# A change to a kernel

A Trainium2 kernel in raw Bass. Each change is traced through the code before it is run; then its result is given, and at the end why.

## The inputs

From the reference program:

~~~python
D_MODEL = 1024
BATCH = 1
SEQ = 1024
DEPTH = 1
CHUNK = 64
HEAD_DIM = 64
PLE_DIM = 256
EPS = 1e-6
A_HEADS = 8
A_KV_HEADS = 2
A_GROUP = A_HEADS // A_KV_HEADS
A_WINDOW = 128
A_BAND_CHUNKS = A_WINDOW // CHUNK
A_WIDTH = A_HEADS * HEAD_DIM
A_QKV = (A_HEADS + 2 * A_KV_HEADS) * HEAD_DIM
B_HEADS = 16
B_HEAD_DIM = 64
B_WIDTH = B_HEADS * B_HEAD_DIM
B_GROUPS = 2
B_STATE = 128
B_CONV = 4
B_XBC = B_WIDTH + 2 * B_GROUPS * B_STATE
B_IN = B_WIDTH + B_XBC + B_HEADS
C_HEADS = 8
C_WIDTH = C_HEADS * HEAD_DIM
C_LEFT_CHUNKS = 8
C_BAND_CHUNKS = C_LEFT_CHUNKS + 1
C_REL_FUTURE = CHUNK - 1
C_REL_PAST = 256
C_REL_SIZE = C_REL_FUTURE + C_REL_PAST + 1
C_QKV = 3 * C_WIDTH
MIX_WIDTH = A_WIDTH + B_WIDTH + C_WIDTH
IN_WIDTH = A_QKV + B_IN + C_QKV
PEER_HEADS = 8
PEER_KEYS = 128
PEER_EXPERTS = PEER_KEYS * PEER_KEYS
PEER_KEY_DIM = 256
PEER_TOPK = 16
PEER_TOKEN_BLOCK = 128
kernel_name = "hybrid_stream_swa_ssd_chunkrel_peer"
~~~

The reference program's inputs, by name, type and shape:

~~~text
x: float32 [1, 1024, 1024]
p: float32 [1, 1, 1024, 256]
mix_norm: float32 [1, 1024]
w_in: float32 [1, 1024, 4880]
a_q_norm: float32 [1, 64]
a_k_norm: float32 [1, 64]
a_sinks: float32 [1, 8]
a_out_norm: float32 [1, 512]
b_conv_w: float32 [1, 4, 1536]
b_conv_b: float32 [1, 1536]
b_dt_bias: float32 [1, 16]
b_a_log: float32 [1, 16]
b_d: float32 [1, 16]
b_out_norm: float32 [1, 1024]
c_q_norm: float32 [1, 64]
c_k_norm: float32 [1, 64]
c_rel_bias: float32 [1, 8, 320]
c_out_norm: float32 [1, 512]
w_out: float32 [1, 2048, 1024]
ffn_norm: float32 [1, 1024]
peer_w_query: float32 [1, 1024, 2048]
peer_sub_keys: float32 [1, 8, 2, 128, 128]
peer_u: float32 [1, 16384, 1024]
peer_v: float32 [1, 16384, 1024]
ple_norm: float32 [1, 1024]
ple_w_gate: float32 [1, 1024, 1024]
ple_w_proj: float32 [1, 256, 1024]
~~~

## The kernel

This version passes the check below. Parts that the changes do not touch are left out, as marked.

~~~python
from contextlib import ExitStack
import numpy as np
import concourse.bass as bass
from concourse import mybir
F32 = mybir.dt.float32
U32 = mybir.dt.uint32
ALU = mybir.AluOpType
ACT = mybir.ActivationFunctionType
AX = mybir.AxisListType
P = 128
SEQ, D = 1024, 1024
TILES = SEQ // P
DCH = D // P
# ... lines 14 to 18 left out
B_WIDTH, B_HEADS, B_GROUPS, B_STATE, B_CONV = 1024, 16, 2, 128, 4
# ... lines 20 to 25 left out
PLE = 256
# ... lines 27 to 35 left out
class Core:
    def __init__(self, nc, ctx):
# ... lines 38 to 41 left out
        self.ps = ctx.enter_context(nc.psum_tensor("ps", [P, 8, 512], F32))
        self.wq = ctx.enter_context(nc.sbuf_tensor("wq", [P, 2, DCH, PH // 2 * PKD], F32))
# ... lines 44 to 65 left out
def normalise_input(nc, core, uT, x, gain, sub_keys):
    with ExitStack() as ctx:
        ph = Phase(nc, ctx, "in")
        xn = ph.sb("xn", [P, 2, D])
        gT = ph.sb("gT", [P, DCH])
# ... lines 71 to 93 left out
        def _(act):
            act.wait_ge(consts, 3)
            for t in range(TILES):
# ... lines 97 to 99 left out
                nc.scalar.activation(rstd[:, t:t + 1], rstd[:, t:t + 1], ACT.Sqrt, bias=core.eps[:, 0:1],
                                     scale=1.0 / D).then_inc(rooted, 1)
# ... lines 102 to 105 left out
        def _(dve):
            def normalise(t):
# ... lines 108 to 113 left out
                nc.vector.tensor_scalar(xn[:, t % 2, :], h[:, t, :], rstd[:, t:t + 1], None, ALU.mult).then_inc(xn_full, 1)
            dve.wait_ge(small_in, 16)
            normalise(0)
            for t in range(TILES):
# ... lines 118 to 121 left out
                nc.vector.tensor_tensor(uT[:, :, t * P:(t + 1) * P],
                                        ps[:, 2 * b:2 * b + 2, :].rearrange("p k (c n) -> p (k c) n", n=P),
                                        gT[:].unsqueeze(2).broadcast_to([P, DCH, P]), ALU.mult).then_inc(t_free, 1)
        @block.tensor
        def _(pe):
            pe.wait_ge(consts, 3)
            for t in range(TILES):
# ... lines 129 to 131 left out
                transpose_row(nc, core, ps[:, 2 * (t % 2):2 * (t % 2) + 2, :], xn[:, t % 2, :], DCH).then_inc(t_full, 1)
# ... lines 133 to 144 left out
def transpose_row(nc, core, out, src, n):
    flat = out.rearrange("p k (c n) -> p (k c) n", n=P)
    for c in range(n):
        last = nc.tensor.transpose(flat[:, c, :], src[:, c * P:(c + 1) * P], core.ident[:])
    return last
def attention(nc, core, uT, y, spare, ycol, tag, weights, nq, nkv, ktiles, gains, sinks, rel_bias):
# ... lines 151 to 165 left out
    with ExitStack() as ctx:
        ph = Phase(nc, ctx, tag)
        w = ph.sb("w", [P, DCH, width])
# ... lines 169 to 184 left out
        pT = ph.sb("pT", [P, 2, 4, P])
        w_in_ = [ph.sem(f"w{c}_in") for c in range(0, DCH, 2)]
# ... lines 187 to 203 left out
        def _(sp):
            if rel_bias is not None:
                sp.dma_start(head_row, rel_bias).then_inc(row_in, 16)
            for c in range(0, DCH, 2):
# ... lines 208 to 238 left out
        def _(act):
            def root(t):
                act.wait_ge(sq_free, t + 3)
                part = rstd[:, t * nqk:(t + 1) * nqk]
                nc.scalar.activation(part, part, ACT.Sqrt, bias=core.eps[:, 0:1], scale=1.0 / HD).then_inc(rooted, 1)
            for t in range(TILES):
                act.wait_ge(proj_full, t + 1)
                src = ps[:, 2 * (t % 4):2 * (t % 4) + 2, :].rearrange("p k n -> p (k n)")
                nc.scalar.activation(qk[:, t, :], src[:, 0:nqk * HD], ACT.Copy).then_inc(proj_free, 1)
                act.wait_ge(sq_free, t + 1)
                nc.scalar.activation(sq[:, t % 2, :], src[:, 0:nqk * HD], ACT.Square).then_inc(sq_full, 1)
# ... lines 250 to 254 left out
            def copy_turned(t):
                act.wait_ge(turned, t + 1)
                nc.scalar.activation(qT[0:HD, :], ps[0:HD, bank_q:bank_q + t_banks, :].rearrange("p k n -> p (k n)")[:, 0:nq * P],
                                     ACT.Copy, scale=gain[:, 0:1]).then_inc(qT_full, 1)
                nc.scalar.activation(kT[0:HD, :, bass.ds(t * P + pad, P)],
                                     ps[0:HD, bank_k, 0:nkv * P].rearrange("p (k n) -> p k n", n=P),
                                     ACT.Copy, scale=gain[:, 1:2]).then_inc(kT_full, 1)
# ... lines 262 to 265 left out
            def step(t, par, normalise, scores):
# ... lines 267 to 274 left out
                for u in range(units):
# ... lines 276 to 278 left out
                    nc.scalar.activation(pT[:, n].rearrange("p k n -> p (k n)"), ps[:, bank_p + n, :], ACT.Copy).then_inc(pt_copied, 1)
# ... lines 280 to 282 left out
        def _(dve):
# ... lines 284 to 287 left out
            def extend_rows():
# ... lines 289 to 293 left out
                once.link(nc.vector.tensor_scalar(ext[:, 0:far], head_row[:, REL_SIZE - 1:REL_SIZE].broadcast_to([nq, far]), 1.0, None, ALU.mult))
                nc.vector.tensor_scalar(ext[:, far + REL_SIZE:], head_row[:, 0:1].broadcast_to([nq, pitch - far - REL_SIZE]),
                                        1.0, None, ALU.mult).then_inc(made, 1)
            def make_bias():
                if rel_bias is None:
                    dve.wait_ge(made, 1)
                    once.link(nc.vector.tensor_scalar(bias[:, 1, :], bias[:, 0, :], -1.0, None, ALU.mult))
                    once.link(nc.vector.tensor_tensor(bias[:, 0, :], bias[:, 0, :], bias[:, 1, :], ALU.max))
                    for i in reversed(range(nq)):
                        slope = float(np.float32(2.0 ** (-8.0 * (i + 1) / nq)))
                        once.link(nc.vector.tensor_scalar(bias[:, i, :], bias[:, 0, :], -slope / HD ** -0.5, None, ALU.mult))
                else:
                    dve.wait_ge(bias_in, 16 * nq)
                    flat = bias[:].rearrange("p h k -> p (h k)")
                    once.link(nc.vector.tensor_scalar(flat, flat, HD ** 0.5, None, ALU.mult))
# ... lines 309 to 319 left out
            def normalise_qk(t):
                nc.vector.tensor_tensor(qkn[:].rearrange("p (h d) -> p h d", d=HD),
                                        qk[:, bass.ds(t, 1), :].rearrange("p o (h d) -> p (o h) d", d=HD),
                                        rstd[:, bass.ds(t * nqk, nqk)].unsqueeze(2).broadcast_to([P, nqk, HD]),
                                        ALU.mult).then_inc(qkn_full, 1)
            def read_scores(t, par):
                for i in range(nq):
# ... lines 327 to 329 left out
                    nc.vector.tensor_tensor_reduce(
                        out=logits[:, par, i, :], in0=ps[:, b:b + s_banks, :].rearrange("p k n -> p (k n)")[:, 0:keys],
                        in1=bias[:, i, :], scale=HD ** -0.5, scalar=sink[:, i:i + 1] if sinks is not None else NEG,
                        op0=ALU.add, op1=ALU.max, accum_out=rowmax[:, i:i + 1]).then_inc(s_free, 1)
                dve.wait_ge(s_free, t * nq + (nq + 2))
                nc.vector.tensor_scalar(negmax[:], rowmax[:], -1.0, None, ALU.mult).then_inc(neg_ready, 1)
# ... lines 336 to 360 left out
            def step(t, par, normalise, scores):
# ... lines 362 to 376 left out
                nc.vector.tensor_tensor(
                    y[:, bass.ds(t, 1), ycol:ycol + wq].rearrange("p o (h d) -> p (o h) d", d=HD),
                    ps[:, bank_k, 0:wq].rearrange("p (h d) -> p h d", d=HD),
                    inv[:].unsqueeze(2).broadcast_to([P, nq, HD]), ALU.mult).then_inc(o_free, 1)
            pipeline(dve, begin, step)
        @block.tensor
        def _(pe):
            for t in range(TILES):
# ... lines 385 to 389 left out
                for lo in range(0, width, 512):
                    hi = min(lo + 512, width)
                    for c in range(DCH):
                        if t == 0 and lo == 0 and c % 2 == 0:
                            pe.wait_ge(w_in_[c // 2], 48)
                        last = nc.tensor.matmul(ps[:, b + lo // 512, 0:hi - lo], uT[:, c, t * P:(t + 1) * P],
                                                w[:, c, lo:hi], start=(c == 0), stop=(c == DCH - 1))
# ... lines 397 to 430 left out
            def multiply_unit(t, par, u):
                pe.wait_ge(pt_copied, t * units + (u + 3))
                for j in range(4):
                    i, k = divmod(4 * u + j, ktiles)
                    kv = i * nkv // nq
                    last = nc.tensor.matmul(ps[:, bank_k, i * HD:(i + 1) * HD], pT[:, (par * units + u) % 2, j, :],
# ... lines 437 to 460 left out
def project_out(nc, core, tag, y, nch, gain, w_rows, stream=None, w_query=None):
    with ExitStack() as ctx:
# ... lines 463 to 486 left out
        def _(act):
            with act.Fori(0, TILES // 2) as i:
                for b in range(2):
# ... lines 490 to 494 left out
                    nc.scalar.activation(root, root, ACT.Sqrt, bias=core.eps[:, 0:1], scale=1.0 / (nch * P)).then_inc(rooted, 1)
        @block.vector
        def _(dve):
            def normalise(t, b):
# ... lines 499 to 501 left out
                nc.vector.tensor_scalar(yn[:, b, :], y[:, bass.ds(t, 1), :].rearrange("p o d -> p (o d)"),
                                        rstd[:, bass.ds(t, 1)], None, ALU.mult).then_inc(yn_full, 1)
            def scale(t, b):
                dve.wait_ge(t_full, t + 1)
                nc.vector.tensor_tensor(
                    yT[:, b, :].rearrange("p (c n) -> p c n", n=P),
                    ps[:, 2 * b:2 * b + 2, :].rearrange("p k (c n) -> p (k c) n", n=P)[:, 0:nch, :],
                    gT[:].unsqueeze(2).broadcast_to([P, nch, P]), ALU.mult).then_inc(yT_full, 1)
# ... lines 510 to 518 left out
            scale(0, 0)
            with dve.Fori(0, TILES // 2 - 1) as i:
                for b in range(2):
                    scale(i * 2 + (b + 1), 1 - b)
                    normalise(i * 2 + (b + 2), b)
                    add(i * 2 + b, b)
            scale(TILES - 1, 1)
# ... lines 526 to 568 left out
class ScanTables:
    def __init__(self, nc, ctx):
# ... lines 571 to 579 left out
        self.cs_rows = nc.dram_tensor("b_cs_rows", (HB, P), F32, kind="Internal").ap()
def mixer_b_project(nc, core, uT, z, xbc, tab, io):
# ... lines 582 to 588 left out
    with ExitStack() as ctx:
        ph = Phase(nc, ctx, "bp")
        w = ph.sb("w", [P, 2, DCH, 512])
        wdt = ph.sb("wdt", [P, DCH, B_HEADS])
# ... lines 593 to 599 left out
        first_in = [ph.sem(f"first{c}_in") for c in range(0, DCH, 2)]
# ... lines 601 to 611 left out
        def _(sp):
            for j, col in enumerate(slabs):
# ... lines 614 to 617 left out
                else:
                    for c in range(0, DCH, 2):
# ... lines 620 to 641 left out
        def _(act):
            for u in range(n_z):
# ... lines 644 to 646 left out
                if u == TILES + 1:
                    act.wait_ge(pre, 3)
                    nc.scalar.activation(soft[:, 1, :], soft[:, 1, :], ACT.Exp, scale=-1.0).then_inc(exped, 1)
# ... lines 650 to 670 left out
        def _(dve):
# ... lines 672 to 678 left out
            first.link(nc.vector.scalar_tensor_tensor(soft[:, 1, :], soft[:, 2, :], 2.0, soft[:, 0, :], ALU.mult, ALU.subtract))
            dve.wait_ge(exped, 3)
            first.link(nc.vector.tensor_tensor(tab.dt[:], soft[:, 1, :], soft[:, 2, :], ALU.add))
            first.link(nc.vector.scalar_tensor_tensor(by_tile(dtA[:]), by_tile(tab.dt[:]), -1.0,
                                                      tab.rows[:, 1:2, :].broadcast_to([P, TILES, B_HEADS]), ALU.mult, ALU.mult))
# ... lines 684 to 690 left out
            for j in range(XCH):
# ... lines 692 to 695 left out
                chain.link(nc.vector.tensor_scalar(a, xbc[:, j, 3:], taps[:, j, 3:4], cbias[:, j:j + 1], ALU.mult, ALU.add))
                for k in range(B_CONV - 1):
                    ins = nc.vector.scalar_tensor_tensor(a, xbc[:, j, k:k + SEQ], taps[:, j, k:k + 1], a, ALU.mult, ALU.add)
# ... lines 699 to 702 left out
        def _(pe):
            u = 0
            for j in range(len(slabs)):
                if j:
                    pe.wait_ge(slab_in[j], 16)
                for part in range(8):
                    if u >= 7:
                        pe.wait_ge(unit_copied, u - 6)
                    for c in range(DCH):
# ... lines 712 to 718 left out
                        last = nc.tensor.matmul(ps[:, u % 7, :], lhsT, rhs, start=(c == 0), stop=(c == DCH - 1))
                    last.then_inc(unit_full, 1)
                    u += 1
                if j == 0:
                    pe.wait_ge(small_in, 16 * (2 + B_CONV))
                    for t in range(TILES):
                        for c in range(DCH):
                            last = nc.tensor.matmul(dt_ps[:, t * B_HEADS:(t + 1) * B_HEADS], uT[:, c, t * P:(t + 1) * P], wdt[:, c, :],
                                                    start=(c == 0), stop=(c == DCH - 1))
# ... lines 728 to 734 left out
def mixer_b_scan(nc, core, uT, z, xbc, tab, io):
    XH = B_WIDTH // P
    GH = B_HEADS // B_GROUPS
    with ExitStack() as ctx:
# ... lines 739 to 766 left out
        def _(sp):
            with sp.Fori(0, TILES // 2) as i:
                for b in range(2):
                    sp.wait_ge(seg_full, i * 2 + (b + 1))
                    src = tab.cs_rows[bass.ds((i * 2 + b) * B_HEADS, B_HEADS), :].rearrange("h l -> (h l)")
                    sp.dma_start(bcs[:, b, :], src.partition_broadcast(P)).then_inc(arrived[b], 16)
        @block.gpsimd
        def _(pool):
            def decay_to_end(t, par):
                pool.wait_ge(xdt_full, t + 1)
                nc.gpsimd.tensor_tensor(heads(xend[:, par, :]), heads(xdt[:, par, :]), per_head(of_tile(tab.to_end, t)),
                                        ALU.mult).then_inc(xend_full, 1)
# ... lines 779 to 783 left out
            def step(t, par, ahead, front):
                pool.wait_ge(off_full, t + 1)
                pool.wait_ge(state_full, t + 1)
                nc.gpsimd.tensor_tensor(heads(state[:]), heads(state[:]), per_head(of_tile(tab.whole, t)), ALU.mult).then_inc(faded, 1)
# ... lines 788 to 791 left out
                nc.gpsimd.tensor_tensor(row, yx[:], row, ALU.mult).then_inc(gated, 1)
            pipeline(pool, begin, step)
        @block.scalar
        def _(act):
            def copy_tile(t, par):
                nc.scalar.activation(xs[:, par], xbc[:, :, bass.ds(t * P + 3, P)], ACT.Copy).then_inc(xs_full, 1)
            def decays(t, par):
# ... lines 799 to 801 left out
                for hd in range(B_HEADS):
                    last = nc.scalar.activation(seg[:, par, hd, :], bcs[:, par, hd * P:(hd + 1) * P], ACT.Relu,
                                                bias=tab.cs[:, bass.ds(t * B_HEADS + hd, 1)], scale=-1.0)
                last.then_inc(seg_full, 1)
                act.wait_ge(seg_full, t + 3)
                nc.scalar.activation(seg[:, par], seg[:, par], ACT.Exp, scale=-1.0).then_inc(decay, 1)
# ... lines 808 to 829 left out
        def _(dve):
            def read_x(t, par):
                dve.wait_ge(turned, t + 1)
                nc.vector.tensor_tensor(heads(xdt[:, par, :]), heads(x_ps), per_head(of_tile(tab.dt, t)), ALU.mult).then_inc(xdt_full, 1)
                nc.vector.tensor_tensor(heads(skip[:]), heads(x_ps), per_head(tab.rows[:, 2, :]), ALU.mult).then_inc(x_free, 1)
# ... lines 835 to 839 left out
            def step(t, par, ahead, front):
                dve.wait_ge(off_full, t + 1)
                dve.wait_ge(b_full, t + 1)
                nc.vector.tensor_tensor(heads(yo[:]), heads(off_ps), per_head(of_tile(tab.from_start, t)), ALU.mult).then_inc(yo_full, 1)
                nc.vector.tensor_tensor(cb[:].rearrange("p (g l) -> p g l", l=P), cb_ps[par].rearrange("p (g l) -> p g l", l=P),
                                        tab.tri[:].unsqueeze(1).broadcast_to([P, B_GROUPS, P]), ALU.mult).then_inc(cb_full, 1)
# ... lines 846 to 851 left out
                nc.vector.tensor_tensor(by_group, by_group,
                                        cb[:].rearrange("p (g l) -> p g l", l=P).unsqueeze(2).broadcast_to([P, B_GROUPS, GH, P]),
                                        ALU.mult).then_inc(m_full, 1)
# ... lines 855 to 912 left out
def peer_and_gate(nc, core, hd, out, io):
# ... lines 914 to 917 left out
    with ExitStack() as ctx:
        ph = Phase(nc, ctx, "peer")
        wg = ph.sb("wg", [P, DCH, D])
        wp = ph.sb("wp", [P, PLE // P, D])
        gain_row = ph.sb("gain_row", [P, D])
        gT = ph.sb("gT", [P, DCH])
# ... lines 924 to 927 left out
        h_out = ph.sb("h_out", [P, D])
        un = ph.sb("un", [P, D])
        norm = ph.sb("norm", [P, D])
        uT = ph.sb("uT", [P, DCH, P])
        fT = ph.sb("fT", [P, DCH, P])
        gate = ph.sb("gate", [P, 512])
        ptok = ph.sb("ptok", [P, PLE])
        pT = ph.sb("pT", [P, PLE // P, P])
# ... lines 936 to 938 left out
        top_i = ph.sb("top_i", [P, 2, TOPK], U32)
        top_f = ph.sb("top_f", [P, 2, TOPK])
        rest = ph.sb("rest", [P, 2, PK])
        cand = ph.sb("cand", [P, TOPK, TOPK])
        cand2 = ph.sb("cand2", [P, TOPK * TOPK])
        best = ph.sb("best", [P, TOPK])
        best_i = ph.sb("best_i", [P, TOPK], U32)
        pair_i = ph.sb("pair_i", [P, 2, TOPK], U32)
        pair_f = ph.sb("pair_f", [P, 2 * TOPK])
        hot = ph.sb("hot", [P, 2 * TOPK, TOPK])
        halves = ph.sb("halves", [P, 2, TOPK])
        row_f = ph.sb("row_f", [P, TOPK])
        steps16 = ph.sb("steps16", [P, TOPK])
        idx_all = ph.sb("idx_all", [P, KK], U32)
        gates_all = ph.sb("gates_all", [P, KK])
        idx_u = ph.sb("idx_u", [P, 2, TOPK], U32)
        idx_v = ph.sb("idx_v", [P, 2, TOPK], U32)
        negbest = ph.sb("negbest", [P, 1])
        gexp = ph.sb("gexp", [P, TOPK])
        gsum = ph.sb("gsum", [P, 1])
        dots = ph.sb("dots", [P, 2, TOPK])
        weights = ph.sb("weights", [P, 2, TOPK])
        diag = ph.sb("diag", [P, RING, P])
        stat = ph.sb("stat", [P, 2])
        (held, small_in, wq1_in, wg_in, h_in, p_in,
# ... lines 964 to 976 stand in the diff
        ps, wq, skT = core.ps, core.wq, core.skT
        sum_ps = [ps[:, 2 * b:2 * b + 2, :].rearrange("p k n -> p (k n)") for b in range(2)]
        q_ps, qT_ps, score_ps, misc_ps = (ps[:, b, :] for b in range(4, 8))
        TK = 24
        block = ph.open_block()
        def schedule(eng, begin, group, finish_tail):
            def tile(t, first, last):
                g = t * PH
                two = lambda h: (FIRST + 2 * h, FIRST + 2 * h + 1) if first else None
                group(g, t, 0, v=not first, add=not first, topk=not first, two=two(0))
                group(g + 1, t, 1, v=True, add=not first, topk=not first, finish=not first, two=two(1))
                group(g + 2, t, 2, v=True, topk=not first, finish2=not first, prepare=not last, final_topk=last, two=two(2))
                with eng.Fori(0, 2) as k:
                    for b in range(2):
                        group(g + k * 2 + (3 + b), t, k * 2 + (3 + b), v=True, topk=not last, odd=1 - b)
                group(g + 7, t, 7, v=True, topk=not last)
            begin()
            tile(0, True, False)
            with eng.Fori(1, TILES - 1) as t:
                tile(t, False, False)
            tile(TILES - 1, False, True)
            finish_tail(TILES * PH)
        @block.sync
        def _(sp):
            def load_tile(t):
# ... lines 1002 to 1006 left out
            sp.dma_start(wg[:], io["ple_w_gate"][0].rearrange("(c p) n -> p c n", p=P)).then_inc(wg_in, 16)
            sp.dma_start(wp[:], io["ple_w_proj"][0].rearrange("(c p) n -> p c n", p=P)).then_inc(wg_in, 16)
# ... lines 1009 to 1012 left out
            def fetch_p(t):
                sp.wait_ge(p_copied, t + 1)
                sp.sem_inc(held, 1)
                sp.dma_start(ptok[:], io["p"][0, 0, bass.ds(t * P, P), :]).then_inc(p_in, 16)
            def store(t):
                sp.wait_ge(fin_done, t * 2 + 2)
                sp.sem_inc(held, 1)
                sp.dma_start(out[bass.ds(t * P, P), :], h_out[:]).then_inc(stored, 16)
# ... lines 1021 to 1028 left out
            for half in range(2):
                sp.wait_ge(fin_done, TILES * 2 - 1 + half)
                cols = slice(half * 512, (half + 1) * 512)
                sp.dma_start(out[(TILES - 1) * P:, cols], h_out[:, cols]).then_inc(stored, 16)
            sp.wait_ge(stored, 16 * (TILES + 1))
        @block.gpsimd
        def _(pool):
# ... lines 1036 to 1042 left out
                if s == 0:
                    pool.wait_ge(iv_full, g + 1)
                pool.wait_ge(v_free, g * TOPK + (s + 1))
                pool.sem_inc(held, 1)
                gather(v_ring, s, io["peer_v"][0], idx_v[:, odd, :], v_in)
            def group(g, t, h, v=False, add=True, topk=False, finish=False, prepare=False, odd=None, final_topk=False, two=None, finish2=False):
                odd = h % 2 if odd is None else odd
                pool.wait_ge(iu_full, g + 1)
                for s in range(TOPK):
                    pool.wait_ge(u_free, g * TOPK + (s + 1))
                    pool.sem_inc(held, 1)
                    gather(u_ring, s, io["peer_u"][0], idx_u[:, odd, :], u_in)
                    if v:
                        values(g - 1, s, 1 - odd)
            def tail(g):
                for s in range(TOPK):
                    values(g - 1, s, 1)
            schedule(pool, begin, group, tail)
        @block.scalar
        def _(act):
            def square_and_root(src, at, squared, rooted, n):
                nc.scalar.activation(norm[:], src, ACT.Square, accum_out=stat[:, at:at + 1]).then_inc(squared, 1)
                act.wait_ge(squared, n + 1)
                nc.scalar.activation(stat[:, at:at + 1], stat[:, at:at + 1], ACT.Sqrt, bias=core.eps[:, 0:1],
                                     scale=1.0 / D).then_inc(rooted, 1)
# ... lines 1068 to 1074 stand in the diff
                    act.wait_ge(pre_turned, t * 2 + (half + 1))
                    nc.scalar.activation(uT[:, half * 4:half * 4 + 4, :], misc_ps.rearrange("p (c n) -> p c n", n=P),
                                         ACT.Copy).then_inc(uT_full, 1)
            def q_copy(k):
                act.wait_ge(q_full, k + 1)
                nc.scalar.activation(q[:], q_ps[:, 0:PKD], ACT.Copy).then_inc(q_copied, 1)
            def qT_copy(k):
                act.wait_ge(qT_full, k + 1)
                nc.scalar.activation(qT[:], qT_ps[:, 0:PKD], ACT.Copy).then_inc(qT_copied, 1)
            def gate_exp(k):
                act.wait_ge(best_full, k + 1)
                act.wait_ge(gates_full, k)
                nc.scalar.activation(gexp[:], best[:], ACT.Exp, bias=negbest[:, 0:1], accum_out=gsum[:, 0:1]).then_inc(gexp_full, 1)
            def begin():
                act.sem_inc(p_copied, 1)
                prepare_root(0, begins=True)
                prepare_copy(0)
                for k in range(FIRST):
                    q_copy(k)
                    qT_copy(k)
                    gate_exp(k)
            def diagonal(g, s, odd):
                if s == 0:
                    act.wait_ge(weights_full, g + 1)
                act.wait_ge(v_free, g * TOPK + (s + 1))
                nc.scalar.activation(diag[:, s % RING, :], core.ident[:], ACT.Copy,
                                     scale=weights[:, odd, s:s + 1]).then_inc(diag_full, 1)
            def p_copy(t):
                act.wait_ge(p_turned, t + 1)
                nc.scalar.activation(pT[:], misc_ps[:, 0:PLE].rearrange("p (c n) -> p c n", n=P), ACT.Copy).then_inc(p_copied, 1)
# ... lines 1105 to 1114 stand in the diff
                    if v:
                        diagonal(g - 1, s, 1 - odd)
                    if topk and s == 3:
                        q_copy(g + AHEAD)
                    if topk and s == 5:
                        qT_copy(g + AHEAD)
                    if two and s in (3, 8):
                        q_copy(two[s // 8])
                    if two and s in (5, 10):
                        qT_copy(two[s // 10])
                    if two and s == 11:
                        gate_exp(two[0])
                    if finish and s == 2:
                        p_copy(t - 1)
                        finish_root(t - 1)
                    if (finish and s == 9) or (finish2 and s == 3):
                        gate_half(t - 1, 1 if finish2 else 0)
                    if prepare and s == 6:
                        prepare_root(t + 1)
                    if prepare and s == 13:
                        prepare_copy(t + 1)
                if topk:
                    gate_exp(g + AHEAD)
                if two:
                    gate_exp(two[1])
                act.wait_ge(u_free, g * TOPK + (TOPK + RING))
                nc.scalar.activation(dots[:, odd, :], dots[:, odd, :], ACT.Gelu).then_inc(gelu_full, 1)
# ... lines 1142 to 1151 stand in the diff
            def retrieval(k, slot):
                chain = Chain(dve, topk_link, k * TK)
                def link(ins):
                    chain.link(ins)
                    dve.sem_inc(held, 1)
                def sixteen_best(vals, idx, src, scratch):
                    link(nc.vector.max(vals[:, 0:8], src))
                    link(nc.vector.max_index(idx[:, 0:8], vals[:, 0:8], src))
                    link(nc.vector.match_replace(scratch, vals[:, 0:8], src, -3e38))
                    link(nc.vector.max(vals[:, 8:16], scratch))
                    link(nc.vector.max_index(idx[:, 8:16], vals[:, 8:16], scratch))
                def keys(side):
                    def step():
                        if side == 0:
                            dve.wait_ge(score_full, k + 1)
                            dve.sem_inc(held, 1)
                        sixteen_best(top[:, side, :], top_i[:, side, :], score_ps[:, side * PK:(side + 1) * PK], rest[:, side, :])
                    return step
                def pairs():
                    chain.link(nc.vector.tensor_copy(top_f[:], top_i[:]))
                    chain.link(nc.vector.tensor_tensor(cand[:], top[:, 0, :].unsqueeze(2).broadcast_to([P, TOPK, TOPK]),
                                                       top[:, 1:2, :].broadcast_to([P, TOPK, TOPK]), ALU.add))
                def best_pairs():
                    dve.wait_ge(gexp_full, k)
                    dve.sem_inc(held, 1)
                    sixteen_best(best[:], best_i[:], cand[:].rearrange("p a b -> p (a b)"), cand2[:])
                def unpair():
# ... lines 1179 to 1184 left out
                    chain.link(nc.vector.tensor_tensor(by_side, by_side, top_f[:].unsqueeze(2).broadcast_to([P, 2, TOPK, TOPK]), ALU.mult))
                    chain.link(nc.vector.tensor_reduce(halves[:], by_side, axis=AX.X, op=ALU.add))
                def rows():
                    chain.link(nc.vector.scalar_tensor_tensor(row_f[:], halves[:, 0, :], float(PK), halves[:, 1, :], ALU.mult, ALU.add))
                    nc.vector.tensor_copy(idx_all[:, bass.ds(slot * TOPK, TOPK)], row_f[:]).then_inc(idx_full, 1)
                    assert chain.n == TK, chain.n
                    nc.vector.tensor_scalar(negbest[:], best[:, 0:1], -1.0, None, ALU.mult).then_inc(best_full, 1)
                return keys(0), keys(1), pairs, best_pairs, unpair, rows
            def gates(k, slot):
# ... lines 1194 to 1196 left out
                nc.vector.tensor_scalar(gates_all[:, bass.ds(slot * TOPK, TOPK)], gexp[:], gsum[:, 0:1], None,
                                        ALU.mult).then_inc(gates_full, 1)
            def rstd_of(at, rooted, link, n):
                dve.wait_ge(rooted, n + 1)
                nc.vector.reciprocal(stat[:, at:at + 1], stat[:, at:at + 1]).then_inc(link, 1)
                dve.wait_ge(link, n + 1)
            def prepare(t):
                rstd_of(0, pre_root, pre_link, t)
                nc.vector.scalar_tensor_tensor(norm[:], h_next[:], stat[:, 0:1], gain_row[:], ALU.mult, ALU.mult).then_inc(norm_full, 1)
            def copy_rows(dst, b, slot, full):
                nc.vector.tensor_copy(dst[:, b, :], idx_all[:, bass.ds(slot * TOPK, TOPK)]).then_inc(full, 1)
            def begin():
                dve.sem_inc(u_free, RING)
                dve.sem_inc(sum_read, 2)
                dve.wait_ge(small_in, 32)
                dve.wait_ge(iota_done, 1)
                prepare(0)
                for k in range(FIRST):
                    for step in retrieval(k, k):
                        step()
                    if k == 0:
                        dve.wait_ge(idx_full, 1)
                        copy_rows(idx_u, 0, 0, iu_full)
                        gates(0, 1)
            def weigh(g, slot, odd):
                dve.wait_ge(gelu_full, g + 1)
                dve.wait_ge(gates_full, g + 1)
                nc.vector.tensor_tensor(weights[:, odd, :], dots[:, odd, :], gates_all[:, bass.ds(slot * TOPK, TOPK)],
                                        ALU.mult).then_inc(weights_full, 1)
            def add_sum(g, h, odd):
                dve.wait_ge(v_free, g * TOPK + (TOPK + RING))
                dve.wait_ge(sum_read, g + 2)
                src, dst = (h_next, h_sum) if h == 2 else (h_sum, h_out) if h == 1 else (h_sum, h_sum)
                return nc.vector.tensor_tensor(dst[:], sum_ps[odd], src[:], ALU.add)
            def finish_sum(t, g, odd):
                dve.wait_ge(stored, t * 16)
# ... lines 1233 to 1248 stand in the diff
            def group(g, t, h, v=False, add=True, topk=False, finish=False, prepare=False, odd=None, final_topk=False, two=None, finish2=False):
                runtime = odd is not None
                odd = h % 2 if odd is None else odd
                if topk:
                    ks = retrieval(g + AHEAD, (h + AHEAD) % PH if not runtime else h - 3)
                if not runtime and h == 0:
                    dve.wait_ge(u_free, g * TOPK + RING)
                    nc.vector.scalar_tensor_tensor(un[:], h_next[:], stat[:, 0:1], gain_row[:], ALU.mult, ALU.mult).then_inc(un_taken, 1)
                    dve.wait_ge(un_taken, t + 1)
                if two:
                    ks2 = [step for k in two for step in retrieval(k, k)]
                    at = [6, 7, 8, 9, 9, 10, 13, 13, 14, 14, 15, 15]
                for s in range(TOPK):
                    dve.wait_ge(u_in[s % RING], g * 64 + 16 * (s // RING + 1))
                    row = u_ring[:, s % RING, :]
                    nc.vector.tensor_tensor_reduce(out=row, in0=row, in1=un[:], scale=1.0, scalar=0.0, op0=ALU.mult, op1=ALU.add,
                                                   accum_out=dots[:, odd, s:s + 1]).then_inc(u_free, 1)
                    if s == 0 and v:
                        weigh(g - 1, h, 1 - odd)
                    if s == 1 and add:
                        if finish:
                            finish_sum(t - 1, g - 2, odd)
                        else:
                            add_sum(g - 2, h if not runtime else 3, odd).then_inc(sum_read, 1)
                    if s == 3:
                        copy_rows(idx_v, odd, h, iv_full)
                    if two and s == 5:
                        gates(two[0] - 1, two[0])
                    if two and s == 12:
                        gates(two[0], two[1])
                    if two:
                        for step, when in zip(ks2, at):
                            if when == s:
                                step()
                    if s == 4 and (topk or runtime or h < 7):
                        dve.wait_ge(idx_full, g + 2)
                        copy_rows(idx_u, 1 - odd, (h + 1) % PH if not runtime else h + 1, iu_full)
                    if topk and 7 <= s <= 12:
                        ks[s - 7]()
                    if topk and s == 5:
                        gates(g + AHEAD - 1, h - 3 if runtime else (h + AHEAD) % PH)
# ... lines 1290 to 1296 stand in the diff
                        finish_half(t - 1, 1 if finish2 else 0)
                    if prepare and s == 10:
                        prepare_dve(t + 1)
            def tail(g):
# ... lines 1301 to 1311 stand in the diff
        def _(pe):
            def prepare(t, begins=False):
                if not begins:
                    pe.wait_ge(fin_mul, (t - 1) * 2)
                for half in range(2):
                    pe.wait_ge(norm_full, t + 1)
                    if half:
                        pe.wait_ge(uT_full, t * 2 + 1)
                    for c in range(4):
                        last = nc.tensor.transpose(misc_ps[:, c * P:(c + 1) * P], norm[:, (half * 4 + c) * P:(half * 4 + c + 1) * P],
                                                   core.ident[:])
                    last.then_inc(pre_turned, 1)
            def query(k, slot, t):
                pe.wait_ge(uT_full, t * 2 + 2)
                pe.wait_ge(q_copied, k)
                half, at = 0, slot
                if isinstance(slot, int):
                    half, at = divmod(slot, PH // 2)
                if half:
                    pe.wait_ge(wq1_in, 16)
                for c in range(DCH):
                    last = nc.tensor.matmul(q_ps[:, 0:PKD], uT[:, c, :], wq[:, half, c, bass.ds(at * PKD, PKD)],
                                            start=(c == 0), stop=(c == DCH - 1))
                last.then_inc(q_full, 1)
            def turn_query(k):
                pe.wait_ge(q_copied, k + 1)
                for side in range(2):
                    last = nc.tensor.transpose(qT_ps[:, side * P:(side + 1) * P], q[:, side * P:(side + 1) * P], core.ident[:])
                last.then_inc(qT_full, 1)
            def scores(k, slot):
                pe.wait_ge(qT_copied, k + 1)
                pe.wait_ge(idx_full, k)
                for side in range(2):
                    last = nc.tensor.matmul(score_ps[:, side * PK:(side + 1) * PK], qT[:, side * P:(side + 1) * P],
                                            skT[:, bass.ds(slot * 2 + side, 1), :].rearrange("p o k -> p (o k)"), start=True, stop=True)
                last.then_inc(score_full, 1)
            def begin():
                pe.sem_inc(v_free, RING)
                prepare(0, begins=True)
                pe.wait_ge(core.wq0_in, 16)
                for k in range(FIRST):
                    query(k, k, 0)
                    turn_query(k)
                    scores(k, k)
            def values(g, s, odd):
                if s == 0:
                    pe.wait_ge(sum_read, g + 1)
                pe.wait_ge(diag_full, g * TOPK + (s + 1))
                pe.wait_ge(v_in[s % RING], g * 64 + 16 * (s // RING + 1))
                for half in range(2):
                    last = nc.tensor.matmul(sum_ps[odd][:, half * 512:(half + 1) * 512], diag[:, s % RING, :],
                                            v_ring[:, s % RING, half * 512:(half + 1) * 512], start=(s == 0), stop=(s == TOPK - 1))
                last.then_inc(v_free, 1)
            def turn_p(t):
                pe.wait_ge(p_in, t * 16 + 16)
                pe.wait_ge(fin_mul, t * 2)
# ... lines 1368 to 1395 stand in the diff
                runtime = odd is not None
                odd = h % 2 if odd is None else odd
                slot = (h + AHEAD) % PH if not runtime else h - 3
                late = runtime or h + AHEAD >= PH
                for s in range(TOPK):
                    if v:
                        values(g - 1, s, 1 - odd)
                    if two and s in (1, 6):
                        query(two[s // 6], two[s // 6], 0)
                    if two and s in (3, 8):
                        turn_query(two[s // 8])
                    if two and s in (5, 12):
                        scores(two[s // 12], two[s // 12])
                    if topk and s == 1:
                        query(g + AHEAD, slot, t + 1 if late else t)
                    if topk and s == 3:
                        turn_query(g + AHEAD)
                    if topk and s == 5:
                        scores(g + AHEAD, slot)
                    if finish and s == 0:
                        turn_p(t - 1)
                    if finish and s in (5, 6):
                        finish_turn(t - 1, s - 5)
                    if (finish and s == 8) or (finish2 and s == 2):
                        gate_half(t - 1, 1 if finish2 else 0)
                    if (finish and s == 9) or (finish2 and s == 3):
                        ple_half(t - 1, 1 if finish2 else 0)
                    if prepare and s == 12:
                        prepare_pe(t + 1)
# ... lines 1425 to 1436 stand in the diff
    with ExitStack() as ctx:
        core = Core(nc, ctx)
        with ExitStack() as mixers:
            core.h = mixers.enter_context(nc.sbuf_tensor("h", [P, TILES, D], F32))
            uT = core.wq[:, 0]
            outputs = core.wq[:, 1].rearrange("p c n -> p (c n)")
            z = core.wq[:, 1]
            y = outputs[:, 0:TILES * A_WIDTH].rearrange("p (t n) -> p t n", t=TILES)
            spare = outputs[:, TILES * A_WIDTH:]
            normalise_input(nc, core, uT, io["x"][0], io["mix_norm"][0], io["peer_sub_keys"][0])
            mixer_a(nc, core, uT, y, spare, io)
            mixer_c(nc, core, uT, y, spare, io)
            mixer_b(nc, core, uT, z, stream, io)
        peer_and_gate(nc, core, stream, out[0], io)
_INS = ["x", "p", "mix_norm", "w_in", "a_q_norm", "a_k_norm", "a_sinks", "a_out_norm", "b_conv_w", "b_conv_b", "b_dt_bias",
        "b_a_log", "b_d", "b_out_norm", "c_q_norm", "c_k_norm", "c_rel_bias", "c_out_norm", "w_out", "ffn_norm",
        "peer_w_query", "peer_sub_keys", "peer_u", "peer_v", "ple_norm", "ple_w_gate", "ple_w_proj"]
def kernel(**inputs):
    import concourse.bacc as bacc
    from concourse.bass_utils import run_bass_kernel_spmd
    nc = bacc.Bacc("TRN2", target_bir_lowering=False, num_devices=1)
    arrays = {name: np.ascontiguousarray(inputs[name]) for name in _INS}
    io = {name: nc.dram_tensor(name, a.shape, mybir.dt.from_np(a.dtype), kind="ExternalInput").ap() for name, a in arrays.items()}
    out = nc.dram_tensor("out", (1, SEQ, D), F32, kind="ExternalOutput").ap()
    build(nc, io, out)
    r = run_bass_kernel_spmd(nc, [arrays], core_ids=[0])
    return r.results[0]["out"]
~~~

## The check

Each version is built for the chip and then run in the instruction-level simulator with its race detector on. The run must end, and the outputs must be finite and agree with the reference within bounds. A version can fail by a data race, a semaphore race, a deadlock, NaN or inf, wrong values, a read of memory that it has not written, or a refusal by the build. The simulator fills memory that was never written with NaN and refuses most reads of bytes that still belong to an earlier tile.

## Change 1, to the kernel above

~~~diff
--- before.py
+++ after.py
@@ -964,13 +964,13 @@
          pre_sq, pre_root, pre_link, norm_full, pre_turned, uT_full,
          q_full, q_copied, qT_full, qT_copied, score_full, topk_link, idx_full, best_full, gexp_full, gates_full, gate_link, un_taken,
          u_free, v_free, iu_full, iv_full, gelu_full, weights_full, diag_full, sum_read,
-         fin_sum, fin_sq, fin_root, fin_link, fin_norm, fin_turned, fin_copied, p_turned, p_copied,
+         fin_sum, fin_sq, fin_root, fin_link, fin_turned, fin_copied, p_turned, p_copied,
          gate_full, gate_copied, ple_full, fin_mul, fin_done, stored, iota_done) = ph.sems(
             "held small_in wq1_in wg_in h_in p_in "
             "pre_sq pre_root pre_link norm_full pre_turned uT_full "
             "q_full q_copied qT_full qT_copied score_full topk_link idx_full best_full gexp_full gates_full gate_link un_taken "
             "u_free v_free iu_full iv_full gelu_full weights_full diag_full sum_read "
-            "fin_sum fin_sq fin_root fin_link fin_norm fin_turned fin_copied p_turned p_copied "
+            "fin_sum fin_sq fin_root fin_link fin_turned fin_copied p_turned p_copied "
             "gate_full gate_copied ple_full fin_mul fin_done stored iota_done")
         u_in = [ph.sem(f"u{j}_in") for j in range(RING)]
         v_in = [ph.sem(f"v{j}_in") for j in range(RING)]
@@ -1068,7 +1068,7 @@
             def prepare_root(t, begins=False):
                 act.wait_ge(h_in, t * 16 + 16)
                 if not begins:
-                    act.wait_ge(fin_copied, (t - 1) * 2)
+                    act.wait_ge(fin_sq, t - 1)
                 square_and_root(h_next[:], 0, pre_sq, pre_root, t)
             def prepare_copy(t):
                 for half in range(2):
@@ -1105,10 +1105,13 @@
             def finish_root(t):
                 act.wait_ge(fin_sum, t + 1)
                 square_and_root(h_out[:], 1, fin_sq, fin_root, t)
-            def gate_half(t, half):
+            def gate_half(t, half, tail=False):
                 act.wait_ge(gate_full, t * 2 + (half + 1))
-                act.wait_ge(fin_done, t * 2 + half) if half else None
-                nc.scalar.activation(gate[:], misc_ps, ACT.Sigmoid).then_inc(gate_copied, 1)
+                act.wait_ge(fin_link, t + 1)
+                if half:
+                    act.wait_ge(fin_done, t * 2 + half)
+                nc.scalar.activation(gate[:], score_ps if tail and half else misc_ps, ACT.Sigmoid,
+                                     scale=stat[:, 1:2]).then_inc(gate_copied, 1)
             def group(g, t, h, v=False, add=True, topk=False, finish=False, prepare=False, odd=None, final_topk=False, two=None, finish2=False):
                 odd = h % 2 if odd is None else odd
                 for s in range(TOPK):
@@ -1142,10 +1145,11 @@
             def tail(g):
                 for s in range(TOPK):
                     diagonal(g - 1, s, 1)
-                p_copy(TILES - 1)
+                    if s == 4:
+                        p_copy(TILES - 1)
                 finish_root(TILES - 1)
                 for half in range(2):
-                    gate_half(TILES - 1, half)
+                    gate_half(TILES - 1, half, tail=True)
             schedule(act, begin, group, tail)
         @block.vector
         def _(dve):
@@ -1233,16 +1237,16 @@
                 add_sum(g, 1, odd).then_inc(fin_sum, 1)
                 dve.wait_ge(fin_sum, t + 1)
                 dve.sem_inc(sum_read, 1)
-            def finish_norm(t):
-                rstd_of(1, fin_root, fin_link, t)
-                nc.vector.tensor_scalar(norm[:], h_out[:], stat[:, 1:2], None, ALU.mult).then_inc(fin_norm, 1)
-            def finish_copy(t, half):
+            def finish_copy(t, half, tail=False):
                 dve.wait_ge(fin_turned, t * 2 + (half + 1))
-                nc.vector.tensor_tensor(fT[:, half * 4:half * 4 + 4, :], misc_ps.rearrange("p (c n) -> p c n", n=P),
+                src = score_ps if tail and half else misc_ps
+                nc.vector.tensor_tensor(fT[:, half * 4:half * 4 + 4, :], src.rearrange("p (c n) -> p c n", n=P),
                                         gT[:, half * 4:half * 4 + 4].unsqueeze(2).broadcast_to([P, 4, P]), ALU.mult).then_inc(fin_copied, 1)
-            def finish_half(t, half):
+            def finish_half(t, half, tail=False):
                 dve.wait_ge(ple_full, t * 2 + (half + 1))
-                nc.vector.tensor_tensor(gate[:], misc_ps, gate[:], ALU.mult).then_inc(fin_mul, 1)
+                dve.wait_ge(gate_copied, t * 2 + (half + 1))
+                src = misc_ps if not tail else qT_ps if half else q_ps
+                nc.vector.tensor_tensor(gate[:], src, gate[:], ALU.mult).then_inc(fin_mul, 1)
                 dve.wait_ge(fin_mul, t * 2 + (half + 1))
                 part = h_out[:, half * 512:(half + 1) * 512]
                 nc.vector.tensor_tensor(part, part, gate[:], ALU.add).then_inc(fin_done, 1)
@@ -1290,7 +1294,7 @@
                     if final_topk and s == 15:
                         gates(g + AHEAD, (h + AHEAD + 1) % PH)
                     if finish and s == 4:
-                        finish_norm(t - 1)
+                        rstd_of(1, fin_root, fin_link, t - 1)
                     if finish and s in (6, 7):
                         finish_copy(t - 1, s - 6)
                     if (finish and s == 11) or (finish2 and s == 5):
@@ -1301,11 +1305,11 @@
                 weigh(g - 1, 0, 1)
                 add_sum(g - 2, 0, 0).then_inc(sum_read, 1)
                 finish_sum(TILES - 1, g - 1, 1)
-                finish_norm(TILES - 1)
                 for half in range(2):
-                    finish_copy(TILES - 1, half)
+                    finish_copy(TILES - 1, half, tail=True)
+                rstd_of(1, fin_root, fin_link, TILES - 1)
                 for half in range(2):
-                    finish_half(TILES - 1, half)
+                    finish_half(TILES - 1, half, tail=True)
             prepare_dve = prepare
             schedule(dve, begin, group, tail)
         @block.tensor
@@ -1368,28 +1372,34 @@
                 for c in range(PLE // P):
                     last = nc.tensor.transpose(misc_ps[:, c * P:(c + 1) * P], ptok[:, c * P:(c + 1) * P], core.ident[:])
                 last.then_inc(p_turned, 1)
-            def finish_turn(t, half):
-                pe.wait_ge(fin_norm, t + 1)
-                if half:
+            def finish_turn(t, half, tail=False):
+                pe.wait_ge(fin_sum, t + 1)
+                if not half:
+                    pe.wait_ge(p_copied, t + 2)
+                elif not tail:
                     pe.wait_ge(fin_copied, t * 2 + 1)
-                else:
-                    pe.wait_ge(p_copied, t + 2)
+                dst = score_ps if tail and half else misc_ps
                 for c in range(4):
-                    last = nc.tensor.transpose(misc_ps[:, c * P:(c + 1) * P], norm[:, (half * 4 + c) * P:(half * 4 + c + 1) * P],
+                    last = nc.tensor.transpose(dst[:, c * P:(c + 1) * P], h_out[:, (half * 4 + c) * P:(half * 4 + c + 1) * P],
                                                core.ident[:])
                 last.then_inc(fin_turned, 1)
-            def gate_half(t, half):
+            def gate_half(t, half, tail=False):
                 pe.wait_ge(wg_in, 32)
                 pe.wait_ge(fin_copied, t * 2 + 2)
-                if half:
+                if half and not tail:
                     pe.wait_ge(fin_mul, t * 2 + 1)
+                dst = score_ps if tail and half else misc_ps
                 for c in range(DCH):
-                    last = nc.tensor.matmul(misc_ps, fT[:, c, :], wg[:, c, half * 512:(half + 1) * 512], start=(c == 0), stop=(c == DCH - 1))
+                    last = nc.tensor.matmul(dst, fT[:, c, :], wg[:, c, half * 512:(half + 1) * 512], start=(c == 0), stop=(c == DCH - 1))
                 last.then_inc(gate_full, 1)
-            def ple_half(t, half):
-                pe.wait_ge(gate_copied, t * 2 + (half + 1))
+            def ple_half(t, half, tail=False):
+                dst = misc_ps if not tail else qT_ps if half else q_ps
+                if tail:
+                    pe.wait_ge(p_copied, t + 2)
+                else:
+                    pe.wait_ge(gate_copied, t * 2 + (half + 1))
                 for c in range(PLE // P):
-                    last = nc.tensor.matmul(misc_ps, pT[:, c, :], wp[:, c, half * 512:(half + 1) * 512], start=(c == 0), stop=(c == PLE // P - 1))
+                    last = nc.tensor.matmul(dst, pT[:, c, :], wp[:, c, half * 512:(half + 1) * 512], start=(c == 0), stop=(c == PLE // P - 1))
                 last.then_inc(ple_full, 1)
             prepare_pe = prepare
             def group(g, t, h, v=False, add=True, topk=False, finish=False, prepare=False, odd=None, final_topk=False, two=None, finish2=False):
@@ -1425,12 +1435,14 @@
             def tail(g):
                 for s in range(TOPK):
                     values(g - 1, s, 1)
-                turn_p(TILES - 1)
+                    if s == 1:
+                        turn_p(TILES - 1)
+                    if s in (7, 10):
+                        ple_half(TILES - 1, s // 10, tail=True)
                 for half in range(2):
-                    finish_turn(TILES - 1, half)
+                    finish_turn(TILES - 1, half, tail=True)
                 for half in range(2):
-                    gate_half(TILES - 1, half)
-                    ple_half(TILES - 1, half)
+                    gate_half(TILES - 1, half, tail=True)
             schedule(pe, begin, group, tail)
 def build(nc, io, out):
     stream = nc.dram_tensor("stream", (SEQ, D), F32, kind="Internal").ap()
~~~

### Trace

1. Hunks in order.
   - `fin_norm` leaves both the unpacking tuple and the name string.
   - `prepare_root` waits `fin_sq >= t - 1` instead of `fin_copied >= (t - 1) * 2`; `norm` and `stat[:, 0:1]` lie behind it.
   - ACT `gate_half` gains a `fin_link` wait, `scale=stat[:, 1:2]`, and `score_ps` for the tail's half 1.
   - The ACT tail does `p_copy` at s == 4.
   - DVE loses `finish_norm`; `finish_copy` and `finish_half` get tail banks, and `finish_half` gains a `gate_copied` wait.
   - The group calls only `rstd_of`; the DVE tail calls it after the copies.
   - PE transposes `h_out` instead of `norm`. The tail spreads over `misc_ps`, `score_ps`, `q_ps`, `qT_ps` (banks 7, 6, 4, 5), with `turn_p` at s == 1 and `ple_half` at s == 7 and 10.

2. Semaphore names: one name leaves each list at the same place, so the unpacking stays aligned. No printed line still uses `fin_norm`.

3. Arithmetic. The gate matmul has `fT[:, c, :]` as stationary operand, so its output partitions are tokens. `stat[:, 1:2]` holds one 1/rms per token. The sum of h·g·w, scaled by 1/rms inside Sigmoid, equals the old value. ScalarE computes func(scale*in + bias) and takes a per-partition scale; PSUM is readable by it. Legal and equal up to rounding.

4. Is `stat[:, 1:2]` the reciprocal when ACT reads it? `rstd_of(1, fin_root, fin_link, t)` increments `fin_link` on the reciprocal; ACT waits `fin_link >= t + 1`. Next tile's Square accumulates into the same column. The Sigmoid of (t, 1) leads to `gate_copied`, DVE multiply and add, `fin_done` 2t+2, the store, then `dve.wait_ge(stored, t * 16)` for the following tile, then `fin_sum`, which `finish_root` awaits. Ordered.

5. `norm`, after the weakened wait. In tile t, `prepare_root(t+1)` waits `fin_sq >= t`, met by the Square of `finish_root(t-1)`, the only finish writer left. At tile 1 this is 1, at tile 6 it is 6, at tile 0 it is 0 with no earlier finish. PE's earlier reads of `norm` in prepare are covered by ACT's own `pre_turned` wait in `prepare_copy`. DVE's write follows `pre_root`. Could `finish_root` overwrite `norm` while PE transposes it? `prepare_copy(t)` waited `pre_turned` 2t+2 earlier on ACT, so no.

6. The removed `fin_copied` wait also protected `stat[:, 0:1]`, which DVE reads for `un` in group 0. Does `fin_sq` cover that? DVE runs `dve.wait_ge(un_taken, t + 1)` in group 0, and only in group 1 increments `fin_sum`; ACT's `finish_root(t-1)` waits that before its Square. The read is complete before `fin_sq` reaches t. In tile 0 the old threshold was also 0; the guard there is `h_in` 32, whose load line is left out and unchanged.

7. `h_out` gets a new PE reader. It is written by `add_sum(...).then_inc(fin_sum, 1)`, and PE waits `fin_sum >= t + 1`. The in-place add of `finish_half` could overtake the transposes: in the loop `ple_full` comes after both `finish_turn` calls on PE, whose matmuls complete in program order. In the tail `ple_full` 15 and 16 come before the transposes, so it protects nothing. There `dve.wait_ge(gate_copied, ...)` needs `gate_full`, issued after both transposes; DVE also waited `fin_turned` 15 and 16. ACT's Square read precedes `fin_root`, which DVE awaited. Closed.

8. The `gate` buffer: DVE's multiply needs ACT's Sigmoid. Previously PE carried this via `ple_full`; in the tail the explicit `gate_copied` 15, 16 carries it. The Sigmoid of half 1 waits `fin_done` 15, so the half-0 add has read `gate`. Half 0 of the next tile is behind `stored` and `fin_sum`, as in step 4.

9. Loop use of `misc_ps`: p transpose, `p_copied` t+2, transpose 0, `fin_copied` 2t+1, transpose 1, `fin_copied` 2t+2, gate matmul, `gate_copied`, ple, `fin_mul`. Every reuse still has its wait; the next prepare on PE waits `fin_mul` for both halves.

10. Tail banks, t = 7. The runtime slot h - 3 equals h + AHEAD - 8, giving AHEAD = 5, so the last query is k = 63, in group 58.
   - `q_ps`: `turn_query(63)` waited `q_copied` 64, so ACT had read it before `ple_half(7, 0)`.
   - `qT_ps`: `scores(63)` waited `qT_copied` 64.
   - `score_ps`: its last readers are DVE's top-k steps in group 58. PE's write follows `fin_sum` 8, far later on DVE; between them stand DVE waits on the chain and on `idx_full`, so those reads have completed.
   - Gate half 1 on `score_ps` waits `fin_copied` 16, after DVE has read the transposes there.
   - ACT reads bank 7 while PE fills bank 6: different banks, no collision. DVE reads bank 4 or 5 only after `ple_full`, and PE has no later write there.

11. Early `turn_p(7)` at s == 1: waits `p_in` 128 and `fin_mul` 14. The latter is reached by `finish_half(6, 1)` in group 58. `fetch_p(7)` needs `p_copied` 8, made by `p_copy(6)` in group 57. SP's placement of that call is left out; its printed waits do not need the tail.
   - `pT` is overwritten by `p_copy(7)`, after `p_turned` 8, which follows `ple_half(6, 1)` on PE.

12. Tail hang? PE: values 0, 1, `turn_p`, values 2 to 7. ACT: diagonals 0 to 4, then `p_copy`. PE's turn needs only diagonals 0 and 1. PE's values 5 wait for ACT's diagonal after `p_copy`, which PE has already enabled. `ple_half` at 7 waits `p_copied` 9, already issued on ACT before diagonal 5. `s // 10` gives 0 and 1. No cycle.
   - Ending: `fin_sum` 8 frees ACT root and PE turns; DVE copies, then `rstd_of`; gate 0 and gate 1 on PE need only `fin_copied` 16. ACT gate 0 needs `fin_link` 8, DVE half 0 needs `gate_copied` 15, ACT gate 1 needs `fin_done` 15. It all terminates.

13. Loop hang: ACT's new wait at s == 9 needs DVE's reciprocal at s == 4, which needs ACT's root at s == 2. The order is forward.

14. `fT` is rewritten by `finish_copy` after `fin_turned`, behind the previous tile's gate matmuls on PE. Each DVE instruction has at most one PSUM tensor. The transposes write fp32 into one 512-column bank.

15. No fault is found. The riskiest new access is the tail's in-place add into `h_out` with `ple_full` raised early; `dve.wait_ge(gate_copied, t * 2 + (half + 1))` and the `fin_turned` waits close it. Next is the weakened `norm`/`stat` guard, closed through `un_taken` and `fin_sum`. The forecast is that the version should pass.

Verdict before the run: it passes the check (chance of passing: 88 in 100).

### Result

The version passed the check.

## Why change 1 passed

A near version deadlocked:

~~~text
DeadlockException: Deadlock detected!
simulate(): machine quiescent with 26 timeline(s) still parked — deadlock:
  core 0 I-10195: parked on SemWait { wait: SyncWait { sync_type: semaphore, id: 177, ant_name: Some("peer_fin_sq"), wait_mode: sem_ge_imm, wait_value: Some(1), wait_reg: None }, receive_overhead_ns: 8 }
  core 0 I-12027: parked on SemWait { wait: SyncWait { sync_type: semaphore, id: 156, ant_name: Some("peer_pre_root"), wait_mode: sem_ge_imm, wait_value: Some(2), wait_reg: None }, receive_overhead_ns: 7 }
[cut]
~~~

From that version to this one:

~~~diff
--- before.py
+++ after.py
@@ -1069,5 +1069,5 @@
                 act.wait_ge(h_in, t * 16 + 16)
                 if not begins:
-                    act.wait_ge(fin_sq, t)
+                    act.wait_ge(fin_sq, t - 1)
                 square_and_root(h_next[:], 0, pre_sq, pre_root, t)
             def prepare_copy(t):
~~~

The weakened guard in `prepare_root` is the easiest place to break. The group of tile t with `prepare` calls `prepare_root(t + 1)`, so `act.wait_ge(fin_sq, t - 1)` asks for 0 in tile 0, 1 in tile 1 and 6 in tile 6. `finish_root(t - 1)` runs one group earlier on ACT, raises `fin_sq` to t and already waits for it, so the guard is met when reached. Tile 0 has no finish, and 0 needs none.

The near version asked `fin_sq` for its own argument. In tile 0 that is 1, but the first increment is in `finish_root(0)`, which ACT issues in tile 1, behind this wait. The message shows exactly this: one wait on `peer_fin_sq` for 1, and one on `peer_pre_root` for 2. The second is likely DVE's `rstd_of(0, pre_root, pre_link, 1)`, which needs the root ACT never issued. The code decides the rule: a wait must not need an increment issued later on the same in-order queue.

The tail's new risk is the in-place add to `h_out`, since `ple_full` now rises before the transposes. DVE's waits for `fin_turned` 15 and 16 in the two `finish_copy` calls, which come before `finish_half` on its queue, already close it. `dve.wait_ge(gate_copied, t * 2 + (half + 1))` also covers it, because `gate_copied` follows `gate_full`, which PE raises after both transposes. What that line alone orders in the tail is DVE's multiply after ACT's Sigmoid has written `gate`. Removing it was not run.

On a chip. No chip run of this version is shown, and a pass in the simulator leaves that open.

The trace in hindsight. The forecast was right. Step 5 decided the place where the near version broke: its thresholds 0, 1 and 6 for tiles 0, 1 and 6 recount correctly, and the producer stands earlier on ACT. Step 7 closed the tail's `h_out` hazard by true waits; of the two that it names, the `fin_turned` waits are enough alone, and step 8 gives what `gate_copied` is needed for. Step 6 leaned on the left-out `h_in` load for tile 0, though printed lines close it: ACT ends each group with `act.wait_ge(u_free, g * TOPK + (TOPK + RING))`, and in group 0 those increments follow the read of `stat[:, 0:1]` on DVE. Step 11 left the placement of `fetch_p(7)` open; the pass shows that it does not hang in the simulator.

To carry over. When a wait in a software-pipelined kernel is moved to another semaphore, put the caller's real argument into the threshold for the first tile, and check that the increment it needs is not issued later on the waiting engine's own queue.
